# A change to a kernel

A Trainium2 kernel in raw Bass for eight cores. Each change is traced through the code before it is run; then its result is given, and at the end why.

## The inputs

From the reference program:

~~~python
D_MODEL = 1024
BATCH = 1
SEQ = 1024
DEPTH = 1
CHUNK = 64
HEAD_DIM = 64
ATT_HEADS = (D_MODEL // 2) // HEAD_DIM
ATT_KV_HEADS = ATT_HEADS // 4
ATT_GROUP = ATT_HEADS // ATT_KV_HEADS
WINDOW = 128
WINDOW_CHUNKS = WINDOW // CHUNK
RWKV_HEADS = (D_MODEL // 2) // HEAD_DIM
ATT_WIDTH = ATT_HEADS * HEAD_DIM
KV_WIDTH = ATT_KV_HEADS * HEAD_DIM
RWKV_WIDTH = RWKV_HEADS * HEAD_DIM
MIX_WIDTH = ATT_WIDTH + RWKV_WIDTH
DECAY_LORA = 64
AAA_LORA = 64
GATE_LORA = 128
ATT_PROJ = ATT_WIDTH + 2 * KV_WIDTH
RWKV_PROJ = 3 * RWKV_WIDTH + DECAY_LORA + AAA_LORA + GATE_LORA
IN_PROJ = ATT_PROJ + RWKV_PROJ
ATT_SPLITS = [ATT_WIDTH, ATT_WIDTH + KV_WIDTH]
RWKV_SPLITS = [RWKV_WIDTH, 2 * RWKV_WIDTH, 3 * RWKV_WIDTH,
               3 * RWKV_WIDTH + DECAY_LORA, 3 * RWKV_WIDTH + DECAY_LORA + AAA_LORA]
D_FF = 2816
CONV_WIDTH = 3
NORM_EPS = 1e-6
GN_EPS = HEAD_DIM * 1e-5
kernel_name = "hymba_swa_sink_rwkv7_convglu_sandwich"
_drawn_inputs = setup_inputs
def setup_inputs(seed: int = 0) -> dict:
    key = jax.random.key(seed)
    ks = jax.random.split(key, 24)
    L = DEPTH
    nrm = lambda k, shape, scale: jax.random.normal(k, shape, jnp.float32) * scale
    gain = lambda k, n: 1.0 + nrm(k, (L, n), 0.02)
    return {
        "x": nrm(ks[0], (BATCH, SEQ, D_MODEL), 1.0),
        "norm_mix_pre": gain(ks[1], D_MODEL),
        "w_in": nrm(ks[2], (L, D_MODEL, IN_PROJ), D_MODEL ** -0.5),
        "attn_sinks": nrm(ks[3], (L, ATT_HEADS), 0.5),
        "rwkv_mu": jax.random.uniform(ks[4], (L, RWKV_PROJ), jnp.float32, 0.0, 1.0),
        "rwkv_w0": jax.random.uniform(ks[5], (L, RWKV_WIDTH), jnp.float32, -5.0, 1.0),
        "rwkv_w_w2": nrm(ks[6], (L, DECAY_LORA, RWKV_WIDTH), DECAY_LORA ** -0.5),
        "rwkv_a0": nrm(ks[7], (L, RWKV_WIDTH), 0.1),
        "rwkv_w_a2": nrm(ks[8], (L, AAA_LORA, RWKV_WIDTH), AAA_LORA ** -0.5),
        "rwkv_w_g2": nrm(ks[9], (L, GATE_LORA, RWKV_WIDTH), GATE_LORA ** -0.5),
        "rwkv_k_k": 0.85 + nrm(ks[10], (L, RWKV_WIDTH), 0.05),
        "rwkv_k_a": 1.0 + nrm(ks[11], (L, RWKV_WIDTH), 0.05),
        "rwkv_r_k": nrm(ks[12], (L, RWKV_HEADS, HEAD_DIM), 0.1),
        "rwkv_ln_w": gain(ks[13], RWKV_WIDTH),
        "rwkv_ln_b": nrm(ks[14], (L, RWKV_WIDTH), 0.01),
        "w_out": nrm(ks[15], (L, MIX_WIDTH, D_MODEL), MIX_WIDTH ** -0.5),
        "norm_mix_post": gain(ks[16], D_MODEL),
        "norm_ffn_pre": gain(ks[17], D_MODEL),
        "ffn_w_up": nrm(ks[18], (L, D_MODEL, 2 * D_FF), D_MODEL ** -0.5),
        "ffn_conv_w": nrm(ks[19], (L, CONV_WIDTH, 2 * D_FF), CONV_WIDTH ** -0.5),
        "ffn_conv_b": nrm(ks[20], (L, 2 * D_FF), 0.01),
        "ffn_w_down": nrm(ks[21], (L, D_FF, D_MODEL), D_FF ** -0.5),
        "norm_ffn_post": gain(ks[22], D_MODEL),
    }
def setup_inputs(seed=0):
    import zlib
    import numpy as np
    out = dict(_drawn_inputs(seed))
    spreads = {}
    factors = {'attn_sinks': 3.284,
     'rwkv_ln_w': 3.805,
     'rwkv_ln_b': 7.996,
     'norm_mix_post': 3.477,
     'norm_ffn_pre': 3.439,
     'ffn_conv_b': 6.858,
     'norm_ffn_post': 4.904}
    for name, (base, spread) in spreads.items():
        noise = np.random.default_rng([zlib.crc32(name.encode()), seed]).standard_normal(out[name].shape)
        drawn = base * np.exp(spread * noise) if base else spread * noise
        out[name] = __import__('jax').numpy.asarray(drawn.astype(out[name].dtype))
    for name, factor in factors.items():
        out[name] = (out[name] * factor).astype(out[name].dtype)
    return out
~~~

## The kernel

This version passes the check below. Parts that the changes do not touch are left out, as marked.

~~~python
from contextlib import ExitStack
import numpy as np
import concourse.bass as bass
from concourse import mybir
P = 128
CORES, SEQ, D, FF = 8, 1024, 1024, 2816
OWN = SEQ // CORES
HALF = 512
HALO = 2
OT = OWN + HALO
KT = D // P
CH, HD, HEADS, NP = 64, 64, 8, 4
TILES = SEQ // P
CHUNKS = SEQ // CH
# ... lines 15 to 17 left out
BATCH, BLK = 4, 32
BLOCKS = P // BLK
RAWS, SPLITS, DRAWS, FARS = 4, 2, 3, 8
# ... lines 21 to 30 left out
MAIN = ["wa"] + [f"k{p}" for p in range(NP)] + [f"v{p}" for p in range(NP)]
OWNP = [f"q{p}" for p in range(NP)] + ["ka", "va"] + [f"r{p}" for p in range(NP)] + ["gd"]
OUTS = [f"o{m}" for m in range(KT)]
# ... lines 34 to 36 left out
RING = OUTS[RAWS:] + UPS
SPLIT = MAIN + [f"{n}+" for n in MAIN]
UNIT = {n: i for i, n in enumerate(SPLIT + OWNP + OUTS + UPS)}
# ... lines 40 to 42 left out
        self.e, self.sem, self.n = e, sem, 0
    def add(self, inst):
        inst.then_inc(self.sem, 1)
        self.n += 1
        return self.n
    def settle(self):
        self.e.wait_ge(self.sem, self.n)
def build(nc, a, out):
    with ExitStack() as ctx:
        def sem(name):
            return ctx.enter_context(nc.semaphore(name))
# ... lines 54 to 61 left out
        banks = ctx.enter_context(nc.psum_tensor("banks", [P, 8, 512], F32))
        bank = [banks[:, b, :] for b in range(8)]
        ROWS, XS, US, SS = (banks[:, 2 * n:2 * n + 2, :] for n in range(4))
# ... lines 65 to 67 left out
        ident2, lower2, upper2, uppeq2 = (cst[:, 384 + CH * n:384 + CH * n + CH] for n in range(4))
# ... lines 69 to 80 left out
        wend = sb("wend", [P, NP, CHUNKS])
        H = [sb(f"H{n}", [P, NP, HD]) for n in range(4)]
# ... lines 83 to 85 left out
        v_own = sb("v_own", [P, NP, OT])
# ... lines 87 to 101 left out
        G = sb("G", [P, BATCH, HEADS, CH])
# ... lines 103 to 105 left out
        vbuf = [sb(f"vbuf{h}", [P, NP, HALF]) for h in range(2)]
# ... lines 107 to 124 left out
        an, bt = [], []
# ... lines 126 to 129 left out
        at = [hi_at[0]]
# ... lines 131 to 133 left out
        at = [split_at]
        Tt = sb("Tt", [P, BATCH, HEADS, 2, BLK], at=at)
        That = sb("That", [P, BATCH, HEADS, BLK], at=at)
        at = [xraw1_at]
        Vt, Kt = ([sb(f"{n}{i}", [P, 2, 2, 2, HD], at=at) for i in range(2)] for n in ("Vt", "Kt"))
        XV = sb("XV", [P, 2, 2, 2, HD], at=at)
        X = [sb(f"X{i}", [P, 2, 2, HD], at=at) for i in range(2)]
        HW = [sb(f"HW{i}", [P, NP, HD], at=at) for i in range(2)]
        assert at[0] <= hi_at[0]
        at = [hi_at[1]]
        Tfull = [sb(f"Tfull{i}", [P, HEADS, CH], at=at) for i in range(2)]
        Bt = [sb(f"Bt{i}", [P, 2, 2, 2, HD], at=at) for i in range(2)]
        U = [sb(f"U{i}", [P, 2, 2, HD], at=at) for i in range(4)]
        Dg = [sb(f"Dg{i}", [P, NP, 2, HD], at=at) for i in range(2)]
        assert at[0] <= lo_at[1]
        at = [xraw1_at]
        far = [sb(f"far{n}", [P, D], at=at) for n in range(4)]
        assert at[0] <= hi_at[0]
        at = [hi_at[1]]
        far += [sb(f"far{4 + n}", [P, D], at=at) for n in range(4)]
        assert at[0] <= lo_at[1]
        at = [ksq_at]
        Wb = sb("Wb", [P, HEADS, BLK], at=at)
        MKA = [sb(f"MKA{i}", [P, 2, 2, 2, CH], at=[wa_at + 2048 * i]) for i in range(2)]
        at = [hi_at[0]]
# ... lines 159 to 165 left out
        at = [lo_at[0]]
        pr = sb("pr", [P, HEADS, KEYS], at=at)
        pT = sb("pT", [P, HEADS, 2, P], at=at)
        at = [split_at]
        RT, y_own, ysq = (sb(n, [P, NP, OT], at=at) for n in ("RT", "y_own", "ysq"))
        MRBh, MRKh = (sb(n, [P, 2, 2, HALO], at=at) for n in ("MRBh", "MRKh"))
        assert at[0] <= split_at + 8192
        at = [split_at + 8192]
        MRB, MRK = (sb(n, [P, 2, 2, 2, CH], at=at) for n in ("MRB", "MRK"))
        at = [G_at]
# ... lines 176 to 178 left out
        at = [k_at]
        msq, mt, hT = (sb(n, [P, KT, OT], at=at) for n in ("msq", "mt", "hT"))
        assert at[0] <= v_at
        at = [lo_at[1]]
# ... lines 183 to 186 left out
        at = [hi_at[0]]
        dhi, dlo = (x + [sb(n, [P, D], F32R, at=at)] for n, x in (("dhi2", whi), ("dlo2", wlo)))
        at = [v_at]
        draw = [sb(f"draw{n}", [P, D], at=at) for n in range(DRAWS)]
        htok = sb("htok", [P, 2, HALF], at=at)
        at = [lo_at[0]]
# ... lines 193 to 197 left out
        par_in, normed, gate_tanh = sem("par_in"), sem("normed"), sem("gate_tanh")
        const_in, late_in, table_in, x_own_in = sem("const_in"), sem("late_in"), sem("table_in"), sem("x_own_in")
        omu_made, state_zero = sem("omu_made"), sem("state_zero")
        gate_made, tk_made, key_made, key_decayed = sem("gate_made"), sem("tk_made"), sem("key_made"), sem("key_decayed")
        inverse_order, inverted, expanded, w_cleared = (sem(n) for n in ("inverse_order", "inverted", "expanded", "W_cleared"))
        w_out, w_kept, t21_out, t21_kept = sem("W_out"), sem("W_kept"), sem("T21_out"), sem("T21_kept")
        w_raw = [sem(f"w_raw{n}") for n in range(RAWS)]
        x_in = [sem(f"x_or_far_unit_in{n}") for n in range(8)]
        y_out = sem("y_out")
        vec_sem, act_sem, pool_sem = sem("vec_order"), sem("act_order"), sem("pool_order")
        x_squared, x_folded, x_summed, x_root, xn_made, xhi_made, xlo_vec, xlo_pool = (
# ... lines 209 to 214 stand in the diff
        sig_made, a_made, scanned, first_made, Ei_made, Ep_made, kk_scaled, b_made, prepared = (
            sem(n) for n in ("sig_made", "a_made", "scanned", "first_made", "Ei_made", "Ep_made", "kk_scaled", "b_made", "prepared"))
        last_E = sem("last_E")
        g_out, g_kept, mka_out, mka_kept = sem("g_out"), sem("g_kept"), sem("mka_out"), sem("mka_kept")
        rows_out, rows_kept = sem("rows_out"), sem("rows_kept")
        xv_out, xv_kept, x_out, x_kept, y_partial = (sem(n) for n in ("XV_out", "XV_kept", "X_out", "X_kept", "y_partial"))
        state_out, state_kept = sem("state_out"), sem("state_kept")
        u_out, u_kept, state_decayed, ends_made = sem("U_out"), sem("U_kept"), sem("state_decayed"), sem("ends_made")
        r_scaled, mr_out, mr_kept, y_made, y_copied = (
            sem(n) for n in ("r_scaled", "MR_out", "MR_kept", "y_made", "y_copied"))
# ... lines 225 to 246 left out
        def slot(name):
            if name in RING:
# ... lines 249 to 259 stand in the diff
            first = P * (t % BATCH) + (CH * c if c else 0)
            return slice(first, first + (P if c is None else CH))
        def rows_of(n):
            return slice(HD * n, HD * n + HD)
        LAST = TILES - 1
# ... lines 265 to 271 left out
            return 2 * (p % 2) + p // 2
        def solver_head(p, c):
# ... lines 274 to 293 stand in the diff
            def load(name):
                n = UNIT[name]
                old = n - RAWS
                if old >= len(SPLIT):
                    e.wait_ge(unit_used, old - len(SPLIT) + 1)
# ... lines 299 to 301 left out
            def load_ring(name):
# ... lines 303 to 305 left out
                elif n >= FARS:
                    before = UNIT[OUTS[n - FARS]] if n < len(ring) else UNIT[RING[n - len(ring)]]
# ... lines 308 to 353 left out
        def _(e):
# ... lines 355 to 409 left out
            def own(n):
                name = OWNP[n]
                cols = {"q": slice(HALF - OT, HALF), "k": slice(HALF - KEYS, HALF), "v": slice(HALF - KEYS, HALF)}.get(
# ... lines 413 to 419 stand in the diff
                    e.wait_ge(shifted, len(SPLIT) + n - 2 - 6 + 1)
                w = slot(name)[:].rearrange("p (k n) -> p k n", k=KT)
                for k in range(KT):
                    m = e.matmul(own_bank(n)[:, 0:cols.stop - cols.start], w[:, k, :], xraw[1][:, k, cols], start=k == 0, stop=k == KT - 1)
                m.then_inc(unit_used, 1)
            def decays(n):
# ... lines 426 to 432 left out
                if n:
                    e.wait_ge(decay_tanh, n)
                    e.wait_ge(a_made, n)
                e.matmul(bank[4][:], lora[0:HD, ps], wa[0:HD, ts], start=True, stop=True).then_inc(lora_w, 1)
                e.matmul(bank[5][:], lora[HD:P, ps], wa[HD:P, ts], start=True, stop=True).then_inc(lora_a, 1)
            def spread_norm(n):
                h, p = n // NP, n % NP
                e.wait_ge(k_norm, h + 1)
                if n:
                    e.wait_ge(kk_scaled, n)
# ... lines 443 to 457 stand in the diff
                    for p, odd in BY_SOLVER:
                        ts = tokens(t, c)
# ... lines 460 to 466 stand in the diff
                h, i = u // len(MAIN), u % len(MAIN)
                long_projection(u, {1: 1, 3: 2, 5: 3} if h and i == 5 else {})
# ... lines 469 to 472 left out
                if u >= len(MAIN):
                    if i < NP:
                        spread_norm(i)
                if NP * 2 <= u < 3 * NP:
                    decays(u - 2 * NP)
# ... lines 478 to 489 stand in the diff
                m.then_inc(done, 1)
            def rows(t, n):
# ... lines 492 to 499 stand in the diff
                        e.wait_ge(t21_kept, t + 1)
                if n == 2 or t:
                    e.wait_ge(rows_kept, i - 1 if n == 1 else i)
                if n == 1:
                    e.wait_ge(ends_made, t + 1)
# ... lines 505 to 507 left out
                x, pair, first = (vbuf, kbuf, bt)[n][t // BATCH], (XS, ROWS, ROWS)[n], (256, 0, 0)[n]
                for c in range(2):
                    for p, odd in BY_SEAT:
                        to = first + P * (p // 2) + CH * c
                        m = e.matmul(pair[rows_of(seat(odd, p)), p % 2, to:to + CH], x[rows_of(odd), p, tokens(t, c)],
                                     Dg[t % 2][rows_of(odd), place(p), c, :] if n else ident2[rows_of(odd)],
                                     start=True, stop=True, skip_group_check=True)
                m.then_inc(rows_out, 1)
# ... lines 516 to 522 stand in the diff
                    for p, odd in BY_SEAT:
                        to = 256 + P * (p // 2) + CH * c
                        m = e.matmul(US[rows_of(seat(odd, p)), p % 2, to:to + CH], kbuf[h][rows_of(odd), p, tokens(t, c)],
                                     an[h][rows_of(odd), p, tokens(t, c)], start=t == 0, stop=True, skip_group_check=True)
                m.then_inc(mka_out, 1)
            def merge_W(t):
                e.wait_ge(inverted, t // BATCH + 1)
# ... lines 530 to 535 stand in the diff
                        m = e.matmul(W_bank(t)[CH * c:CH * c + BLK, 256 + BLK * n:256 + BLK * n + BLK], G[rows_of(c), t % BATCH, n, 0:BLK],
                                     Tt[rows_of(c), t % BATCH, n, 0, :], start=True, stop=True, skip_group_check=True)
                m.then_inc(w_out, 1)
            def merge_T21(t):
                e.wait_ge(w_kept, t + 1)
# ... lines 541 to 546 stand in the diff
                                     Wb[rows_of(c), n, :], start=True, stop=True, skip_group_check=True)
                m.then_inc(t21_out, 1)
            def values_seen(t):
                e.wait_ge(mka_kept, t + 1)
                e.wait_ge(rows_kept, 3 * t + 1)
                for c in range(2):
                    for p, odd in BY_SEAT:
                        s, to = seat(odd, p), 256 + P * (p % 2) + CH * c
                        m = e.matmul(XS[rows_of(solver(odd, p)), cross(p), to:to + CH], MKA[t % 2][rows_of(s), p % 2, p // 2, c, :],
                                     Vt[t % 2][rows_of(s), p % 2, p // 2, c, :], start=True, stop=True, skip_group_check=True)
                m.then_inc(xv_out, 1)
            def turned_inverse(t, c, p, odd):
                return Tfull[t % 2][rows_of(solver(odd, p)), solver_head(p, c), :]
            def values_solved(t):
                e.wait_ge(expanded, t + 1)
# ... lines 562 to 568 stand in the diff
                        e.matmul(US[rows_of(seat(odd, p)), cross(p), to:to + CH], turned_inverse(t, c, p, odd),
                                 XV[rows_of(solver(odd, p)), cross(p), p % 2, c, :], start=c == 0 and p < 2, stop=False, skip_group_check=True)
            def state_seen(n):
                t, c = n // 2, n % 2
                e.wait_ge(*((state_kept, n) if n else (state_zero, 1)))
                if c and t < LAST:
# ... lines 575 to 580 stand in the diff
                                 H[n % 4][rows_of(odd), place(p), :], start=True, stop=True, skip_group_check=True)
                m.then_inc(x_out, 1)
            def state_solved(n):
                t, c = n // 2, n % 2
                e.wait_ge(x_kept, n + 1)
                if c and t < LAST:
                    e.wait_ge(mka_kept, t + 2)
# ... lines 588 to 602 left out
            def step_state(n):
                t, c = n // 2, n % 2
                e.wait_ge(u_kept, n + 1)
                e.wait_ge(rows_kept, 3 * t + 3)
                for p, odd in BY_SEAT:
                    s, to = seat(odd, p), P * c + CH * (p // 2)
# ... lines 609 to 630 stand in the diff
            def scores(j):
                g, jj = j % 2, j // 2
# ... lines 633 to 636 left out
                else:
                    e.wait_ge(rows_kept, 3 * TILES)
# ... lines 639 to 691 left out
            for step, t in SCAN:
                if step[:4] == "ROW_":
# ... lines 694 to 699 stand in the diff
                    merge_T21(t)
                elif step == "X":
# ... lines 702 to 722 left out
            def mixing_output():
# ... lines 724 to 730 left out
                for c in range(2):
                    for p, odd in BY_SEAT:
                        rs = rows_of(seat(odd, p))
                        e.matmul(at(odd, p, c), U[(2 * LAST + c) % 4][rs, cross(p), p % 2, :], MRB[rs, p % 2, p // 2, c, :],
                                 start=c == 0 and p < 2, stop=False, skip_group_check=True)
                for p, odd in BY_SEAT:
                    rs = rows_of(seat(odd, p))
                    e.matmul(halo_at(odd, p), U[(2 * LAST - 1) % 4][rs, cross(p), p % 2, :], MRBh[rs, p % 2, p // 2, :],
                             start=False, stop=False, skip_group_check=True)
                for c in range(2):
                    for p, odd in BY_SEAT:
                        rs = rows_of(seat(odd, p))
                        e.matmul(at(odd, p, c), Vt[LAST % 2][rs, p % 2, p // 2, c, :], MRK[rs, p % 2, p // 2, c, :],
                                 start=False, stop=False, skip_group_check=True)
                for p, odd in BY_SEAT:
                    rs = rows_of(seat(odd, p))
# ... lines 747 to 750 left out
                for p, odd in BY_SEAT:
                    rs = rows_of(odd)
# ... lines 753 to 833 left out
        def _(e):
# ... lines 835 to 870 left out
            def sigmoids(n):
                h, p = n // NP, n % NP
                e.wait_ge(lora_w, n + 1)
                e.activation(half(an, p, h), bank[4][:], ACT.Tanh, bias=halved[:, p:p + 1], scale=0.5).then_inc(decay_tanh, 1)
                e.wait_ge(lora_a, n + 1)
                e.activation(half(bt, p, h), bank[5][:], ACT.Tanh, bias=halved[:, NP + p:NP + p + 1], scale=0.5).then_inc(a_made, 1)
                e.wait_ge(decay_tanh, n + 1)
                e.activation(half(an, p, h), half(an, p, h), ACT.Identity, bias=par[:, MID:MID + 1], scale=0.5).then_inc(sig_made, 1)
            def key_gate(n):
                h, p = n // NP, n % NP
                if n >= 2:
                    e.wait_ge(key_made, n - 1)
                e.wait_ge(a_made, n + 1)
                e.activation(tk[n % 2][:], half(bt, p, h), ACT.Identity, bias=nka[:, p:p + 1], scale=halved[:, KA - W0 + p:KA - W0 + p + 1]).then_inc(tk_made, 1)
            def own(n):
                e.wait_ge(unit_used, n + 1)
                b = own_bank(n)
                if n < 4:
                    e.activation(qh[:, HALO * n:HALO * n + HALO], b[:, 0:HALO], ACT.Copy, scale=HD ** -0.5)
                    e.activation(qs[:, n, :], b[:, 0:OT], ACT.Copy, scale=HD ** -0.5).then_inc(own_copied, 1)
                elif n < 6:
                    e.activation((kT, vT)[n - 4][:], b[:, 0:KEYS], ACT.Copy).then_inc(own_copied, 1)
                else:
                    i = n - 6
                    mu = i if i < 4 else 13
                    e.wait_ge(shifted, len(SPLIT) + max(i - 1, 0))
                    e.activation(pm[i % 2][:, 0:OT], b[:, 1:1 + OT], ACT.Copy, scale=omu[:, mu:mu + 1]).then_inc(pm_made, 1)
            def exponents(n):
                h, p = n // NP, n % NP
                e.wait_ge(scanned, n + 1)
                if n >= 2:
                    e.wait_ge(prepared, n - 1)
                    e.wait_ge(key_decayed, n - 1)
                e.activation(wend[:, place(p), 8 * h:8 * h + 8].unsqueeze(2), Lc[n % 2][:].rearrange("p (c n) -> p c n", c=8)[:, :, CH - 1:CH],
                             ACT.Exp, scale=-DECAY)
                if h:
                    e.activation(E_own[:, p, :], Lc[n % 2][:, HALF - OT:HALF], ACT.Exp, scale=-DECAY).then_inc(last_E, 1)
                e.activation(Ei[n % 2][:], Lc[n % 2][:], ACT.Exp, scale=DECAY).then_inc(Ei_made, 1)
                by_chunk = lambda x: x.rearrange("p (c n) -> p c n", c=8)
                e.activation(by_chunk(half(an, p, h))[:, :, 1:CH], by_chunk(Lc[n % 2][:])[:, :, 0:CH - 1], ACT.Exp, scale=-DECAY).then_inc(Ep_made, 1)
# ... lines 911 to 920 left out
            for u in range(len(SPLIT)):
# ... lines 922 to 945 left out
                if len(MAIN) <= u < len(MAIN) + NP:
                    exponents(u - len(MAIN))
# ... lines 948 to 965 stand in the diff
                    e.wait_ge(unit_used, len(OWNP))
                else:
                    e.wait_ge(state_out, 2 * t - 2)
                pair, first = (XS, ROWS, ROWS)[n], (256, 0, 0)[n]
                e.activation((Vt, Kt, Bt)[n][t % 2][:].rearrange("p a b c n -> p a (b c n)"), pair[:, :, first:first + 256], ACT.Copy).then_inc(rows_kept, 1)
            def kept_W(t):
                e.wait_ge(w_out, t + 1)
                e.wait_ge(*((t21_out, t) if t else (w_cleared, 1)))
                for c in range(2):
                    rs = slice(CH * c, CH * c + BLK)
                    m = e.activation(Wb[rs], W_bank(t)[rs, 256:512].rearrange("p (h n) -> p h n", h=HEADS), ACT.Copy)
                    m.then_inc(*((w_kept, 1) if c else (act_sem, 1)))
            def kept_XV(t):
                e.wait_ge(xv_out, t + 1)
                if t:
                    e.wait_ge(u_out, 2 * t - 1)
                e.activation(XV[:].rearrange("p a b c n -> p a (b c n)"), XS[:, :, 256:512], ACT.Copy).then_inc(xv_kept, 1)
            def kept_X(n):
                e.wait_ge(x_out, n + 1)
                if n >= 2:
                    e.wait_ge(u_out, n - 1)
                e.activation(X[n % 2][:].rearrange("p a b n -> p a (b n)"), XS[:, :, 0:P], ACT.Copy).then_inc(x_kept, 1)
            def kept_U(n):
                e.wait_ge(u_out, n + 1)
                if n >= 4:
                    e.wait_ge(state_out, n - 3)
                c = n % 2
# ... lines 993 to 1012 stand in the diff
            e.wait_ge(gate_tanh, 1)
            e.activation(gd[:], gd[:], ACT.Identity, bias=par[:, MID:MID + 1], scale=0.5).then_inc(gate_made, 1)
# ... lines 1015 to 1088 left out
        def _(e):
# ... lines 1090 to 1134 left out
            def length(h):
# ... lines 1136 to 1177 left out
            def operands(n):
                h, p = n // NP, n % NP
                e.wait_ge(Ep_made, n + 1)
                e.wait_ge(first_made, n + 1)
                v.add(e.scalar_tensor_tensor(half(an, p, h), kkn[n % 2][:], -1.0, half(an, p, h), ALU.mult, ALU.mult))
                e.wait_ge(b_made, n + 1)
                e.wait_ge(Ei_made, n + 1)
                e.scalar_tensor_tensor(half(bt, p, h), half(bt, p, h), 0.5, Ei[n % 2][:], ALU.mult, ALU.mult).then_inc(prepared, 1)
                e.wait_ge(key_made, n + 1)
                e.tensor_tensor(half(kbuf, p, h), half(kbuf, p, h), Ei[n % 2][:], ALU.mult).then_inc(key_decayed, 1)
            def own(n):
                i = n - 6
                b = own_bank(n)
                mu = i if i < 4 else 13
                e.wait_ge(pm_made, len(SPLIT) + i + 1)
                dst = r_own[:, i, :] if i < 4 else gd[:]
                e.scalar_tensor_tensor(dst, b[:, 0:OT], par[:, MU + mu:MU + mu + 1], pm[i % 2][:, 0:OT], ALU.mult, ALU.add).then_inc(shifted, 1)
            def over(x, n):
                return x.unsqueeze(1).to_broadcast([P, n, x.shape[1]])
            def four(b):
# ... lines 1198 to 1209 stand in the diff
                e.wait_ge(xn_made, KT)
                inverse.settle()
                inverse.add(e.transpose(Tblk[:].rearrange("p i c -> p c i"), G[:].rearrange("p t h c -> p c (t h)")[:, BLK:CH, :]))
            def inverses_turned(b):
                e.wait_ge(projected, len(SPLIT))
                if b:
                    e.wait_ge(expanded, BATCH)
                    e.wait_ge(t21_out, BATCH)
                inverse.add(e.transpose(That[:].rearrange("p t h c -> p c (t h)"), Tblk[:].rearrange("p i c -> p c i")))
                e.transpose(Tt[:, :, :, 0, :].rearrange("p t h i -> p i (t h)"), Tblk[:]).then_inc(inverted, 1)
# ... lines 1220 to 1246 left out
            inverse_root_x(0)
            for u in range(len(SPLIT)):
# ... lines 1249 to 1257 stand in the diff
                if u == 4:
                    inverse_root_x(1)
# ... lines 1260 to 1271 left out
                if n == 4:
                    for t in range(BATCH):
                        kept_G(t)
                if h and 5 <= i < 9:
# ... lines 1276 to 1289 stand in the diff
                    e.wait_ge(xv_out, t - 1)
                else:
                    e.wait_ge(lora_a, 2 * NP)
                e.wait_ge(mka_out, t + 1)
                e.tensor_tensor(MKA[t % 2][:].rearrange("p a b c n -> p a (b c) n"), US[:, :, 256:512].rearrange("p a (h n) -> p a h n", h=4),
                                upper2.unsqueeze(1).unsqueeze(1).to_broadcast([P, 2, 4, CH]), ALU.mult).then_inc(mka_kept, 1)
            def kept_W(t):
                e.wait_ge(w_out, t + 1)
                e.wait_ge(t21_out, t)
                for c in range(2):
                    rs = slice(CH * c, CH * c + BLK)
# ... lines 1301 to 1319 stand in the diff
                h2 = slice(4 * (j % 2) + 2 * (j // 2), 4 * (j % 2) + 2 * (j // 2) + 2)
                e.wait_ge(sc_out, j + 1)
# ... lines 1322 to 1345 left out
            def receptance():
# ... lines 1347 to 1355 left out
                e.wait_ge(mka_kept, TILES)
                v.add(e.memset(pr[:, :, 0:CH], 0.0))
            def masked_products(n):
                e.wait_ge(mr_out, n + 1)
                e.tensor_tensor((MRB, MRK)[n][:].rearrange("p a b c n -> p a (b c) n"), XS[:, :, 256 * n:256 * n + 256].rearrange("p a (h n) -> p a h n", h=4),
                                uppeq2.unsqueeze(1).unsqueeze(1).to_broadcast([P, 2, 4, CH]), ALU.mult).then_inc(mr_kept, 1)
            def masked_products_halo():
                e.wait_ge(mr_out, 3)
                for n in range(2):
                    m = e.tensor_tensor((MRBh, MRKh)[n][:], XS[:, :, 8 * n:8 * n + 2 * HALO].rearrange("p a (b n) -> p a b n", b=2),
# ... lines 1366 to 1384 stand in the diff
                    kept_W(t)
                elif step == "STATE":
# ... lines 1387 to 1400 left out
            shares(0, pr[:, :, CH:KEYS], den8, HEADS, WIN)
            shares(1, prh[:], denh, 2, P)
# ... lines 1403 to 1408 stand in the diff
            v.n += 1
            e.wait_ge(y_mean, 1)
            for n in range(2):
                e.scalar_tensor_tensor(two(y_own, n), spot(bank[1 + n]), -1.0 / HD, two(y_own, n), ALU.mult, ALU.add).then_inc(y_centred, 1)
# ... lines 1413 to 1481 left out
        def _(e):
# ... lines 1483 to 1488 left out
            def before(n):
                h, p = n // NP, n % NP
                e.wait_ge(scanned, n + 1)
                e.memset(half(an, p, h).rearrange("p (c n) -> p c n", c=8)[:, :, 0:1], 1.0).then_inc(first_made, 1)
            split_lo(0)
            split_lo(1)
            for u in range(SPLITS, len(SPLIT)):
                split_lo(u)
                if u == 5:
                    e.wait_ge(late_in, 16 * 6)
                    e.tensor_copy(spread_r[:], spread[:]).then_inc(pool_sem, 1)
                if 6 <= u < 10:
                    x_lo(1, 2 * (u - 6))
                n = u - len(MAIN) - 1
                if 0 <= n < NP:
# ... lines 1504 to 1511 stand in the diff
                e.wait_ge(*((t21_kept, t + 1) if t < BATCH else (inverted, 2)))
# ... lines 1513 to 1519 stand in the diff
                        if lower or t >= BATCH:
                            m = e.tensor_copy(Tfull[t % 2][rs, :, BLK * lower:BLK * lower + BLK], Tt[rs, t % BATCH, :, 0, :])
                        else:
                            m = e.tensor_copy(Tfull[t % 2][rs].rearrange("p h (n c) -> p h n c", n=2), Tt[rs, t % BATCH, :, :, :])
# ... lines 1524 to 1530 stand in the diff
                else:
# ... lines 1532 to 1552 stand in the diff
def constants():
    f = np.float32
# ... lines 1555 to 1586 left out
def kernel(**inputs):
# ... lines 1588 to 1624 left out
    for core in range(CORES):
        own = {"x": xt[:, OWN * core:OWN * core + SEQ], "table": tables[core], "tableh": halos[core], "keep": keeps[core]}
# ... lines 1627 to 1633 left out
~~~

## The check

Each version is built for the chip and then run in the instruction-level simulator with its race detector on. The run must end, and the outputs must be finite and agree with the reference within bounds. A version can fail by a data race, a semaphore race, a deadlock, NaN or inf, wrong values, a read of memory that it has not written, or a refusal by the build. The simulator fills memory that was never written with NaN and refuses most reads of bytes that still belong to an earlier tile.

## Change 1, to the kernel above

~~~diff
--- before.py
+++ after.py
@@ -209,6 +209,7 @@
             sem(n) for n in ("x_squared", "x_folded", "x_summed", "x_root", "xn_made", "xhi_made", "xlo_vec", "xlo_pool"))
         hi_made, lo_made, unit_used, projected = sem("hi_made"), sem("lo_made"), sem("unit_used"), sem("projected")
         pm_made, shifted, own_copied = sem("pm_made"), sem("shifted"), sem("own_copied")
+        v_own_copied = sem("v_own_copied")
         th_made, ksq_made, k_summed, k_root, k_norm = (sem(n) for n in ("th_made", "ksq_made", "k_summed", "k_root", "k_norm"))
         lora_w, lora_a, norm_spread = sem("lora_w"), sem("lora_a"), sem("norm_spread")
         decay_tanh = sem("decay_tanh")
@@ -249,11 +250,13 @@
                 return ring[RING.index(name) % len(ring)]
             return raw[UNIT[name] % RAWS]
         def own_bank(n):
-            return bank[2 - n % 2]
+            return bank[n % 2]
         def W_bank(t):
             return bank[7 if t < BATCH else 0]
         def T21_bank(t):
-            return bank[3 - 3 * (t % 2) if t < BATCH else 1]
+            return bank[4 + t % 2 if t < BATCH else 1]
+        def G_pair(t):
+            return US if t < BATCH else XS if t == BATCH + 1 else ROWS
         def half(x, p, h):
             return x[h][:, p, :]
         def tokens(t, c=None):
@@ -274,20 +277,27 @@
             return 4 * (p // 2) + 2 * (p % 2) + c
         BY_SEAT = [(p, odd) for p in (0, 1, 2, 3) for odd in range(2)]
         BY_SOLVER = [(p, odd) for p in (0, 2, 1, 3) for odd in range(2)]
-        INVERT_AT = {(0, 0): (0,), (0, 5): (1, 2), (0, 12): (3, 4), (1, 0): (5,), (1, 5): (6, 7), (1, 12): (8, 9), (2, 0): (10,), (2, 5): (11, 12), (2, 12): (13, 14)}
+        INVERT_AT = {(0, 2): (0, 1), (1, 0): (2,), (1, 1): (3,), (1, 2): (4, 5), (2, 0): (6, 7), (2, 1): (8,), (2, 2): (9, 10),
+                     (3, 0): (11, 12), (3, 1): (13,), (3, 2): (14,)}
         SCAN = []
         for t in range(TILES):
-            n, merge, late = 2 * t, BATCH < t + 1 < TILES, [("W", BATCH), ("T21", BATCH)] if t + 1 == BATCH else []
+            n, merge = 2 * t, BATCH < t + 1 < TILES
+            inverse = lambda i: [("INVERT", j) for j in INVERT_AT.get((t, i), ())]
             if t < LAST:
-                parts = [("X", n), ("KV", t)] + ([("W", t + 1)] if merge else [])
-                parts += [("U", n), ("ROW_V", t + 1)] + ([("T21", t + 1)] if merge else [])
-                parts += [("STATE", n), ("MKA", t + 1), ("ENDS", t + 1), ("X", n + 1), ("EXPAND", t + 1), ("ROW_K", t + 1),
-                          ("U", n + 1), ("XV", t + 1), ("STATE", n + 1), ("ROW_B", t + 1)] + late + [("TXV", t + 1)]
+                if t == 0:
+                    SCAN += [("X", 0), ("KV", 0), ("U", 0), ("G", 4), ("G", 5), ("STATE", 0), ("G", 6), ("HW", 1), ("MKA", 1), ("X", 1), ("G", 7),
+                             ("U", 1), ("ROW_V", 1), ("STATE", 1), ("ROW_K", 1)] + inverse(2) + [("HW", 2), ("XV", 1), ("ROW_B", 1), ("TXV", 1)]
+                    continue
+                SCAN += [("X", n), ("KV", t)] + ([("W", t + 1)] if merge else [])
+                SCAN += [("U", n)]
+                SCAN += [("ROW_V", t + 1), ("STATE", n)] + inverse(0) + [("HW", n + 1)]
+                SCAN += ([("T21", t + 1)] if merge else []) + [("MKA", t + 1), ("X", n + 1), ("ROW_K", t + 1)] + inverse(1)
+                SCAN += [("U", n + 1), ("XV", t + 1), ("STATE", n + 1)] + inverse(2) + [("HW", n + 2), ("ROW_B", t + 1)]
+                SCAN += [("W", BATCH), ("T21", BATCH)] if t + 1 == BATCH else []
+                SCAN += [("TXV", t + 1)]
             else:
-                parts = [("X", n), ("KV", t), ("VALUES", t), ("U", n), ("SCORES", 0), ("STATE", n), ("RT", t), ("SCORES", 1), ("X", n + 1),
+                SCAN += [("X", n), ("KV", t), ("VALUES", t), ("U", n), ("SCORES", 0), ("STATE", n), ("RT", t), ("SCORES", 1), ("X", n + 1),
                          ("SCORES", 2), ("U", n + 1), ("MR", 0), ("SCORES", 3), ("MR", 1), ("SCORES_HALO", t), ("MR_HALO", t)]
-            for n, part in enumerate(parts):
-                SCAN += [part] + [("INVERT", j) for j in INVERT_AT.get((t, n), ())]
         block = ctx.enter_context(nc.Block())
         @block.sync
         def _(e):
@@ -413,7 +423,7 @@
                     name[0], slice(HALF - OT - 1, HALF))
                 e.wait_ge(*landed(name))
                 if n < 2:
-                    e.wait_ge(shifted, len(SPLIT) - 3 * (1 - n))
+                    e.wait_ge(shifted, len(SPLIT) - 1 + n)
                 elif n - 2 < 6:
                     e.wait_ge(own_copied, n - 1)
                 else:
@@ -443,15 +453,17 @@
                 else:
                     e.wait_ge(pool_sem, 1)
                 e.matmul(bank[6][:], spread_r[:, p, :], rn_rows[:], start=True, stop=True).then_inc(norm_spread, 1)
-            count = {"G": 0, "MKA": 0, "W": 0, "T21": 0}
+            count = {"G": 0, "MKA": 0}
             def bank_free(*kinds):
                 for kind in kinds:
-                    if count[kind]:
-                        e.wait_ge({"G": g_kept, "MKA": mka_kept, "W": w_kept, "T21": t21_kept}[kind], count[kind])
+                    if count[kind] and not (kind == "G" and count[kind] == BATCH + 1):
+                        e.wait_ge({"G": g_kept, "MKA": mka_kept}[kind], count[kind])
             def products_G(t):
                 e.wait_ge(prepared, NP * (t // BATCH + 1))
                 e.wait_ge(a_made, NP * (t // BATCH + 1))
-                bank_free("G", "MKA", "W", "T21")
+                bank_free("G")
+                if t >= BATCH:
+                    e.wait_ge(*((x_kept, 1) if t == BATCH + 1 else (rows_kept, 3)))
                 count["G"] += 1
                 h = t // BATCH
                 for c, lower in ((0, 0), (0, 1), (1, 0), (1, 1)):
@@ -460,7 +472,7 @@
                         half_ts = slice(ts.start + BLK * lower, ts.start + BLK * lower + BLK)
                         at = CH * solver(odd, p) + BLK * lower
                         first = 256 + CH * (2 * (p % 2) + c)
-                        m = e.matmul(bank[4 + p // 2][at:at + BLK, first + BLK * (1 - lower):first + CH], an[h][rows_of(odd), p, half_ts],
+                        m = e.matmul(G_pair(t)[at:at + BLK, p // 2, first + BLK * (1 - lower):first + CH], an[h][rows_of(odd), p, half_ts],
                                      bt[h][rows_of(odd), p, ts if lower else half_ts], start=True, stop=True, skip_group_check=True)
                 m.then_inc(g_out, 1)
             for u in range(len(SPLIT)):
@@ -478,12 +490,11 @@
                 if h and i == 4:
                     products_G(0)
             for n in range(NP):
+                if n == NP - 1:
+                    spread_norm(NP)
                 decays(NP + n)
                 own(n)
             own(4)
-            for n in range(3):
-                spread_norm(NP + n)
-                own(5 + n)
             def turn(dst, pieces, done):
                 for n, src in enumerate(pieces):
                     m = e.transpose(dst[:, P * n:P * n + P], src, ident)
@@ -492,8 +503,14 @@
                 i = 3 * t + n
                 if t == 0:
                     if n == 0:
-                        e.wait_ge(t21_kept, BATCH)
+                        e.wait_ge(shifted, len(SPLIT))
+                    elif n == 1:
                         e.wait_ge(shifted, len(SPLIT) + 5)
+                elif t == 1:
+                    if n == 0:
+                        e.wait_ge(g_kept, BATCH + 2)
+                    elif n == 1:
+                        e.wait_ge(g_kept, TILES)
                 elif n == 1:
                     if t > BATCH:
                         e.wait_ge(w_kept, t + 1)
@@ -516,7 +533,7 @@
             def products_MKA(t):
                 e.wait_ge(key_decayed, NP * (t // BATCH + 1))
                 if t == 0:
-                    bank_free("G")
+                    e.wait_ge(t21_kept, BATCH)
                 count["MKA"] += 1
                 h = t // BATCH
                 for c in range(2):
@@ -530,6 +547,7 @@
                 if t < BATCH:
                     e.wait_ge(*((w_kept, t) if t else (k_root, 2)))
                 else:
+                    e.wait_ge(g_kept, TILES)
                     e.wait_ge(rows_kept, 3 * t + (3 if t == BATCH else 0))
                 for n in range(HEADS):
                     for c in range(2):
@@ -541,6 +559,9 @@
                 if t < BATCH:
                     if t >= 2:
                         e.wait_ge(t21_kept, t - 1)
+                    else:
+                        e.wait_ge(decay_tanh, 2 * NP)
+                        e.wait_ge(a_made, 2 * NP)
                 for n in range(HEADS):
                     for c in range(2):
                         m = e.matmul(T21_bank(t)[CH * c:CH * c + BLK, 256 + BLK * n:256 + BLK * n + BLK], That[rows_of(c), t % BATCH, n, :],
@@ -562,7 +583,7 @@
                 e.wait_ge(t21_kept, t + 1)
                 e.wait_ge(xv_kept, t + 1)
                 if t == 0:
-                    bank_free("G", "MKA")
+                    bank_free("MKA")
                 for c in range(2):
                     for p, odd in BY_SEAT:
                         to = P * c + CH * (p % 2)
@@ -575,6 +596,8 @@
                     e.wait_ge(rows_kept, 3 * t + 4)
                 elif n == 0:
                     e.wait_ge(xv_kept, 1)
+                elif n == 1:
+                    e.wait_ge(g_kept, BATCH + 2)
                 for p, odd in BY_SOLVER:
                     to = CH * (p % 2)
                     m = e.matmul(XS[rows_of(solver(odd, p)), p // 2, to:to + CH], an[t // BATCH][rows_of(odd), p, tokens(t, c)],
@@ -609,22 +632,29 @@
                     m = e.matmul(SS[rows_of(odd), p % 2, to:to + CH], Bt[t % 2][rows_of(s), p % 2, p // 2, c, :],
                                  U[n % 4][rows_of(s), cross(p), p % 2, :], start=False, stop=True, skip_group_check=True)
                 m.then_inc(state_out, 1)
-            for t in range(BATCH):
-                merge_W(t)
-                if t:
-                    own(7 + t)
-                else:
-                    spread_norm(2 * NP - 1)
-                merge_T21(t)
-                if t:
-                    products_G(BATCH + t - 1)
+            merge_W(0)
+            spread_norm(NP + 1)
+            own(5)
+            merge_T21(0)
+            merge_W(1)
+            own(6)
+            spread_norm(NP + 2)
+            merge_T21(1)
+            merge_W(2)
+            own(7)
+            merge_T21(2)
+            merge_W(3)
+            spread_norm(2 * NP - 1)
+            own(8)
+            merge_T21(3)
             rows(0, 0)
+            own(9)
             products_MKA(0)
+            own(10)
+            values_seen(0)
             rows(0, 1)
-            products_G(LAST)
-            values_seen(0)
+            values_solved(0)
             rows(0, 2)
-            values_solved(0)
             def keys_values():
                 e.wait_ge(rows_kept, 3 * TILES)
                 turn(bank[0], [vT[:, 0:P], vT[:, P:KEYS]], va_out)
@@ -694,6 +724,8 @@
                     rows(t, "VKB".index(step[4]))
                 elif step == "MKA":
                     products_MKA(t)
+                elif step == "G":
+                    products_G(t)
                 elif step == "W":
                     merge_W(t)
                 elif step == "T21":
@@ -948,18 +980,6 @@
                 if 2 * NP <= u < 3 * NP:
                     sigmoids(u - 2 * NP)
                     key_gate(u - 2 * NP)
-            for n in range(NP):
-                sigmoids(NP + n)
-                if n < 2:
-                    key_gate(NP + n)
-                own(n)
-            own(4)
-            for n in range(2):
-                exponents(NP + n)
-                key_gate(NP + n + 2)
-                own(5 + n)
-            exponents(2 * NP - 2)
-            own(7)
             def kept_rows(t, n):
                 e.wait_ge(rows_out, 3 * t + n + 1)
                 if t < 2:
@@ -993,20 +1013,41 @@
                 e.activation(U[n % 4][:].rearrange("p a b n -> p a (b n)"), US[:, :, P * c:P * c + P], ACT.Copy).then_inc(u_kept, 1)
             def kept_T21(t):
                 e.wait_ge(t21_out, t + 1)
-                e.wait_ge(expanded, t + 1)
+                if t >= BATCH:
+                    e.wait_ge(u_out, 2 * t - 2)
+                    e.wait_ge(pool_sem, 3)
                 for c in range(2):
                     rs = slice(CH * c, CH * c + BLK)
-                    m = e.activation(Tfull[t % 2][rs, :, BLK:CH], T21_bank(t)[rs, 256:512].rearrange("p (h n) -> p h n", h=HEADS), ACT.Copy)
+                    m = e.activation(Tfull[t % 2][rs, :, BLK:CH] if t >= BATCH else Tt[rs, t, :, 1, :], T21_bank(t)[rs, 256:512].rearrange("p (h n) -> p h n", h=HEADS), ACT.Copy)
                     m.then_inc(*((t21_kept, 1) if c else (act_sem, 1)))
-            for t in range(BATCH):
-                kept_W(t)
-                if t:
-                    own(7 + t)
-                else:
-                    exponents(2 * NP - 1)
+            for n in range(NP):
+                sigmoids(NP + n)
+                if n < 2:
+                    key_gate(NP + n)
+                own(n)
+                if n == 1:
+                    e.wait_ge(shifted, len(SPLIT))
+                    e.activation(v_own[:], vbuf[1][:, :, HALF - OT:HALF], ACT.Copy).then_inc(v_own_copied, 1)
+            own(4)
+            for n in range(2):
+                exponents(NP + n)
+                key_gate(NP + n + 2)
+                kept_W(n)
+                own(5 + n)
+                kept_T21(n)
+            exponents(2 * NP - 2)
+            kept_W(2)
+            own(7)
+            kept_T21(2)
+            kept_W(3)
+            own(8)
+            kept_T21(3)
             kept_rows(0, 0)
+            exponents(2 * NP - 1)
+            own(9)
+            own(10)
+            kept_XV(0)
             kept_rows(0, 1)
-            kept_XV(0)
             kept_rows(0, 2)
             e.wait_ge(shifted, len(SPLIT) + 5)
             e.activation(gd[:], gd[:], ACT.Tanh, scale=0.5).then_inc(gate_tanh, 1)
@@ -1198,12 +1239,9 @@
                 return b[:].rearrange("p (a n) -> p a n", a=NP)
             def kept_G(t):
                 e.wait_ge(g_out, t + 1)
-                for odd in range(2):
-                    m = e.tensor_tensor(G[:, t % BATCH, NP * odd:NP * odd + NP, :], bank[4 + odd][:, 256:512].rearrange("p (a n) -> p a n", a=NP),
-                                        over(lower2, NP), ALU.mult)
-                    if odd == 0:
-                        v.add(m)
-                m.then_inc(g_kept, 1)
+                e.tensor_tensor(G[:, t % BATCH, :, :].rearrange("p (b a) n -> p b a n", b=2),
+                                G_pair(t)[:, :, 256:512].rearrange("p b (a n) -> p b a n", a=NP),
+                                lower2.unsqueeze(1).unsqueeze(1).to_broadcast([P, 2, NP, CH]), ALU.mult).then_inc(g_kept, 1)
             inverse = Chain(e, inverse_order)
             def blocks_turned(b):
                 e.wait_ge(g_kept, BATCH * (b + 1))
@@ -1249,9 +1287,11 @@
                 h, i = u // len(MAIN), u % len(MAIN)
                 if h == 0:
                     norm(u)
-                if i == 2 * NP:
+                if i == 2 * NP and h == 0:
                     length(h)
                 shift(u)
+                if i == 2 * NP and h:
+                    length(h)
                 if u in (1, 2):
                     fold_x(1, 2 * (u - 1))
                     fold_x(1, 2 * (u - 1) + 1)
@@ -1276,14 +1316,12 @@
                     for n in (range(3), range(3, 6), range(6, 10), range(10, STEPS))[i - 5]:
                         invert_part(0, n)
             v.settle()
-            for p in range(NP):
-                v.add(e.tensor_copy(v_own[:, p, :], vbuf[1][:, p, HALF - OT:HALF]))
             for n in range(NP, 2 * NP):
                 decay_sums(n)
                 if n > NP:
                     operands(n - 1)
                 keys(n)
-                if NP < n < 2 * NP - 1:
+                if n > NP:
                     own(n + 1)
             def kept_MKA(t):
                 if t >= 2:
@@ -1301,19 +1339,17 @@
                     m = e.tensor_copy(Wb[rs], W_bank(t)[rs, 256:512].rearrange("p (h n) -> p h n", h=HEADS))
                     m.then_inc(*((w_kept, 1) if c else (vec_sem, 1)))
                 v.n += 1
-            def kept_T21(t):
-                e.wait_ge(t21_out, t + 1)
-                for c in range(2):
-                    rs = slice(CH * c, CH * c + BLK)
-                    m = e.tensor_copy(Tt[rs, t, :, 1, :], T21_bank(t)[rs, 256:512].rearrange("p (h n) -> p h n", h=HEADS))
-                    m.then_inc(*((t21_kept, 1) if c else (vec_sem, 1)))
-                v.n += 1
             def kept_state(n):
                 c = n % 2
                 e.wait_ge(state_out, n + 1)
                 e.wait_ge(state_decayed, n + 1)
                 e.tensor_tensor(H[(n + 1) % 4][:].rearrange("p (a b) n -> p a (b n)", a=2), SS[:, :, P * c:P * c + P],
                                 HW[n % 2][:].rearrange("p (a b) n -> p a (b n)", a=2), ALU.add).then_inc(state_kept, 1)
+            def decayed_state(n):
+                e.wait_ge(*((state_kept, n) if n else (state_zero, 1)))
+                if n in (0, 8):
+                    e.wait_ge(Ei_made, NP * (n // 8 + 1))
+                e.tensor_tensor(HW[n % 2][:], H[n % 4][:], wend[:, :, n:n + 1].to_broadcast([P, NP, HD]), ALU.mult).then_inc(state_decayed, 1)
             def biased_scores(j):
                 if j == 0:
                     e.wait_ge(table_in, 16)
@@ -1366,19 +1402,19 @@
                                         uph.unsqueeze(1).unsqueeze(1).to_broadcast([P, 2, 2, HALO]), ALU.mult)
                     m.then_inc(*((mr_kept, 1) if n else (vec_sem, 1)))
                 v.n += 1
-            for t in range(BATCH):
-                kept_T21(t)
-                if t == 0:
-                    operands(2 * NP - 1)
-                else:
-                    kept_G(BATCH + t - 1)
-                if t < BATCH - 1:
-                    own(8 + t)
             kept_MKA(0)
-            kept_G(LAST)
+            operands(2 * NP - 1)
+            own(9)
+            own(10)
+            e.wait_ge(unit_used, len(OWNP))
+            decayed_state(0)
             for step, t in SCAN:
                 if step == "INVERT":
                     invert_part(1, t)
+                elif step == "G":
+                    kept_G(t)
+                elif step == "HW" and t < 2 * TILES - 1:
+                    decayed_state(t)
                 elif step == "MKA":
                     kept_MKA(t)
                 elif step == "W":
@@ -1403,6 +1439,7 @@
             two = lambda x, n: x[:, 2 * n:2 * n + 2, :]
             spot = lambda b: b[:, 0:2 * OT].rearrange("p (a n) -> p a n", a=2)
             e.wait_ge(bonus_out, 1)
+            e.wait_ge(v_own_copied, 1)
             for n in range(2):
                 m = e.tensor_tensor(two(v_own, n), spot(bank[4 + n]), two(v_own, n), ALU.mult)
                 m.then_inc(*((bonus_kept, 1) if n else (vec_sem, 1)))
@@ -1504,8 +1541,7 @@
                     before(n)
             e.wait_ge(k_summed, 2 * NP)
             e.memset(Wb[:], 0.0).then_inc(w_cleared, 1)
-            for n in range(NP, 2 * NP):
-                before(n)
+            e.wait_ge(projected, len(SPLIT))
             for x in Tfull:
                 e.memset(x[:], 0.0).then_inc(pool_sem, 1)
             def expand(t):
@@ -1513,7 +1549,7 @@
                 if t >= 2:
                     e.wait_ge(u_out, 2 * t - 2)
                 e.wait_ge(pool_sem, 3)
-                e.wait_ge(*((state_decayed, 2 * t) if t else (ends_made, 1)))
+                e.wait_ge(*((ends_made, t + 1) if t else (first_made, 2 * NP)))
                 for c in range(2):
                     for lower in range(2):
                         rs = slice(CH * c + BLK * lower, CH * c + BLK * lower + BLK)
@@ -1524,7 +1560,7 @@
                 m.then_inc(expanded, 1)
             def chunk_ends(t):
                 if t:
-                    e.wait_ge(state_decayed, 2 * t - 1)
+                    e.wait_ge(expanded, t)
                 e.wait_ge(Ei_made, NP * (t // BATCH + 1))
                 if t >= 2:
                     e.wait_ge(rows_out, 3 * t - 3)
@@ -1532,21 +1568,14 @@
                     e.wait_ge(projected, len(SPLIT))
                 e.tensor_tensor(Dg[t % 2][:], ident2.unsqueeze(1).unsqueeze(1).to_broadcast([P, NP, 2, HD]),
                                 wend[:, :, 2 * t:2 * t + 2].unsqueeze(3).to_broadcast([P, NP, 2, HD]), ALU.mult).then_inc(ends_made, 1)
-            def decayed_state(n):
-                e.wait_ge(*((state_kept, n) if n else (state_zero, 1)))
-                e.wait_ge(*((ends_made, n // 2 + 2) if n % 2 else (expanded, n // 2 + 1)))
-                if n < 2:
-                    e.wait_ge(unit_used, len(OWNP))
-                e.tensor_tensor(HW[n % 2][:], H[n % 4][:], wend[:, :, n:n + 1].to_broadcast([P, NP, HD]), ALU.mult).then_inc(state_decayed, 1)
+            for n in range(NP, 2 * NP - 1):
+                before(n)
             chunk_ends(0)
-            expand(0)
-            for step, t in SCAN:
-                if step == "X" and t < 2 * TILES - 1:
-                    decayed_state(t)
-                elif step == "EXPAND":
-                    expand(t)
-                elif step == "ENDS":
+            before(2 * NP - 1)
+            for t in range(TILES):
+                if t:
                     chunk_ends(t)
+                expand(t)
             for j in range(PJ):
                 e.wait_ge(dhi_made, j + 1)
                 e.tensor_tensor(dlo[j % DRAWS][:], draw[j % DRAWS][:], dhi[j % DRAWS][:].bitcast(F32), ALU.subtract).then_inc(dlo_made, 1)
~~~

### Trace

1. Hunks in order.
 - New semaphore `v_own_copied`.
 - `own_bank` moves to banks 0/1, `T21_bank` for t < 4 to banks 4/5, and `G_pair` selects US, ROWS or XS.
 - `SCAN` is rebuilt: t = 0 gets its own list, with "G" and "HW" steps; `INVERT_AT` is re-keyed.
 - PE: `own` waits, `bank_free`, `products_G` waits, early `spread_norm(NP)`, `rows` waits for t = 0 and 1, `products_MKA` on `t21_kept`, `merge_W` on `g_kept`, `merge_T21` on the decay semaphores, a new branch in `state_seen`, a new prologue order.
 - ACT: `kept_T21` serves all t; the prologue is reordered; ACT copies `v_own`.
 - DVE: one-instruction `kept_G`, `length(1)` after `shift`, `decayed_state` arrives from Pool, own/operands reordered.
 - Pool: Tfull memsets after `projected`, `chunk_ends` and `expand` in a plain loop.

2. Own banks. Is bank 0 free for `own(0)`? There are 18 SPLIT units. The old waits (15 for bank 2, 18 for bank 1) fit a rotation over four banks: unit 14 on bank 2, unit 16 on bank 0, unit 17 on bank 1. New waits are `len(SPLIT) - 1 + n` = 17 and 18, matching units 16 and 17. The projection lines are left out, so this is an inference, but it agrees. For n = 10 the wait is 18 + 3 = 21, the completion of `own(8)`, which shares bank 0. Consistent.

3. T21 in banks 4/5. `decays` wrote these banks and ACT read them; t < 2 waits `decay_tanh` and `a_made` at 8, both incremented by ACT's reads. t = 2 waits `t21_kept` 1 and t = 3 waits 2. `products_MKA(0)` then waits `t21_kept` 4 before writing US. By the Trainium skill's PSUM page, two engines must not meet in one bank and quadrant; these waits keep them apart.

4. Prologue, could it lock? ACT runs exponents(4), key_gate(6), kept_W(0), own(5), kept_T21(0), then the same for 1. `key_gate(6)` needs `key_made` 5, from DVE keys(4), which needs `spread_norm(4)`; PE now issues that before decays(7). PE W(0) waits `inverted` 1 and `k_root` 2; spread_norm(5) needs keys(4). DVE own(6) follows keys(5) and needs ACT own(6), after kept_W(1), whose PE producer is already issued. DVE own(8) needs ACT own(8), whose wait is 18 + 1, given by DVE own(6). No cycle there.

5. ACT puts kept_rows(0,0) ahead of own(9) and own(10), and it waits `unit_used` 11. Does PE own(10) need anything after that ACT point? It needs `shifted` 21 (DVE own(8)), and `products_MKA(0)` ahead of it needs `t21_kept` 4, already issued by ACT. `values_seen(0)`, which needs `rows_kept` 1, comes after own(10). This closes. Then exponents(7) needs `prepared` 6 from operands(5), already earlier on DVE.

6. rows(0,1) waits `shifted` 23 (DVE own(10)), which follows operands(7). That needs `first_made` 8 from Pool's `before(7)`, after `chunk_ends(0)`. `chunk_ends(0)` waits `Ei_made` 4 and `projected`. expand(0) waits `t21_kept` 1, `first_made` 8 and `pool_sem` 3 (one spread copy, two memsets). So values_solved(0) can pass, and rows(0,2) gives `rows_kept` = 3.

7. Tfull for t >= 4: `kept_T21` no longer waits `expanded`. It writes partitions 64c to 64c+31, columns 32 to 63. Pool's `expand` writes columns 0 to 31 there and columns 32 to 63 on the next 32 partitions. Disjoint. The earlier tile's readers, values_solved(t-2) and state_solved(2t-4) and (2t-3), are all covered by u_out 2t-2 on PE. This closes too.

8. v_own: ACT waits `shifted` 18 before reading vbuf[1], and the DVE multiply waits `v_own_copied` 1. The four DVE copies that left are replaced by a whole-tile write. HW now has both writer and reader on DVE, through `state_decayed` and `state_kept`.

9. SCAN at t = 0 by hand on PE: X 0, KV, U 0, G 4, G 5, STATE 0, G 6, MKA 1, X 1, G 7, U 1, ROW_V 1, STATE 1, ROW_K 1, XV 1, ROW_B 1, TXV 1. G 4 waits `g_kept` 4 and `rows_kept` 3; G 5 waits `x_kept` 1; G 6 waits `g_kept` 6. DVE reaches kept_G(4), kept_G(5), STATE 0, kept_G(6) in the same order. Nothing is stuck so far.

10. Now X 1, which by its naming is `state_seen(1)`: `t, c = n // 2, n % 2` gives t = 0, c = 1. The unchanged line is `if c and t < LAST:` with LAST = 7, so it is true for n = 1. Its body, kept in the hunk, is `e.wait_ge(rows_kept, 3 * t + 4)`, that is `rows_kept` >= 4. Does the added `elif n == 1: e.wait_ge(g_kept, BATCH + 2)` replace this? No: it hangs behind the first condition, so it can never be taken for n = 1.

11. Who brings `rows_kept` to 4? Only ACT's `kept_rows` increments it: three times for t = 0, and the fourth is kept_rows(1,0), which waits `rows_out` 4. `rows_out` 4 is incremented by PE's rows(1,0), the step ROW_V 1. In the old list ROW_V 1 stood between U 0 and STATE 0, ahead of X 1. In the new t = 0 list it stands after X 1, G 7 and U 1.

12. Could line 574 have changed unseen? The neighbouring hunks are `-562,7 +583,7` and `-575,6 +596,8`: both offsets are 21, so no line between them changed. Could the queue pass the wait? The wait sits in PE's own instruction stream, and the skill's TensorE page lets only LDWEIGHTS be pulled ahead, with matmuls kept in program order; rows(1,0)'s matmuls therefore never issue.

13. Middle trips: t = 1 lists ROW_V 2 before X 3, and the wait is `rows_kept` 7, so only t = 0 is broken. Last trip: c = 1 with t = 7 skips the branch.

14. Weighing: the bank moves, Tfull split, v_own copy and prologue order all close on their printed waits. PE stopping at X 1 on `rows_kept` 4, while ROW_V 1 waits behind it, happens on every schedule and before any output is written. The forecast is a hang.

Verdict before the run: it deadlocks (chance of passing: 3 in 100).

### Result

The version deadlocked.

~~~text
DeadlockException: Deadlock detected!
simulate(): machine quiescent with 40 timeline(s) still parked — deadlock:
  core 0 I-1697: parked on SemWait { wait: SyncWait { sync_type: semaphore, id: 177, ant_name: Some("rows_kept"), wait_mode: sem_ge_imm, wait_value: Some(4), wait_reg: None }, receive_overhead_ns: 29 }
  core 0 I-280: parked on SemWait { wait: SyncWait { sync_type: semaphore, id: 114, ant_name: Some("inverted"), wait_mode: sem_ge_imm, wait_value: Some(2), wait_reg: None }, receive_overhead_ns: 0 }
  core 0 I-4497: parked on SemWait { wait: SyncWait { sync_type: semaphore, id: 180, ant_name: Some("X_out"), wait_mode: sem_ge_imm, wait_value: Some(2), wait_reg: None }, receive_overhead_ns: 8 }
[cut]
~~~

## Trying a fix

Step 10 found this fault, with steps 11 and 12: I-1697's `rows_kept` 4 is `state_seen(1)`'s wait, and I-4497's `X_out` 2 is `kept_X(1)` behind it. The printed list is cut. Excluding t = 0 from the first branch makes the added `g_kept` branch reachable and keeps the new order.

~~~diff
--- before.py
+++ after.py
@@ -593,5 +593,5 @@
                 t, c = n // 2, n % 2
                 e.wait_ge(*((state_kept, n) if n else (state_zero, 1)))
-                if c and t < LAST:
+                if c and 0 < t < LAST:
                     e.wait_ge(rows_kept, 3 * t + 4)
                 elif n == 0:
~~~

X 1 then waits for `g_kept` 6, which `kept_G(5)` supplies and G 6 has already required. ROW_V 1 comes later, so XS holds no unread row products; U 1 waits for `x_kept` 2 before ROW_V 1 writes XS. U 1 needs `mka_kept` 2, and MKA 1 precedes it. The remaining risk is a second fault that the early stop hid, in reused buffers or left-out waits. Chance of passing: 77 in 100.

The patched version passed the check.

The run confirms that the deadlock is gone; the pass is the simulator's, and the patched version was not run on a chip. The patch cures the fault, keeps the new t = 0 order and gives up no part of the change. The `g_kept` wait that it makes reachable adds no order on this schedule, since G 6, earlier on TensorE, already waits for the same count.

## Why change 1 failed

The rule, from the code: an in-order engine must not wait for a count that, directly or through another engine, needs one of its own later instructions. Here ACT raises `rows_kept` to 4 only after TensorE has issued ROW_V 1. The old list issued ROW_V 1 before STATE 0 and X 1, which put the row products that the awaited count depends on ahead of its wait. The Trainium skill's hang page lists unsatisfiable semaphore waits as a cause of kernel hangs, so a chip would hang too (not run).

The trace in hindsight. The forecast was right. Steps 10, 11 and 12 decided it, and they hold: the untaken `elif`, the fourth `rows_kept` increment placed behind the wait, and the program order that lets nothing pass it. Recounted: 18 split units, 11 own units, `shifted` 21 for `own(10)`, `rows_kept` 7 for X 3, offsets of 21 on both neighbouring hunks. Step 2 rested on left-out projection lines and said so; step 11's claim that only `kept_rows` increments the semaphore holds for the printed lines. The patched version's pass supports the closings in steps 3 to 8 in the simulator, though no run tested any of those hunks alone.

To carry over. When a schedule list is reordered, recompute for the reordered trip each semaphore wait whose place relative to its producer may have changed, and check that the producer does not depend, directly or through another engine, on an instruction that the waiting engine issues later. When a branch is added to an if/elif chain, check that an earlier condition does not already catch its case.
